# A change to a kernel

A Trainium2 kernel in raw Bass. Each change is traced through the code before it is run; then its result is given, and at the end why.

## The inputs

From the reference program:

~~~python
D_MODEL = 1024
BATCH = 1
SEQ = 512
DEPTH = 1
DEC_BATCH = 8
DEC_SEQ = 1
PAST_LEN = 4096
PAGE_SIZE = 128
SB_HEADS = 8
SB_HEAD_DIM = 64
SB_WIDTH = SB_HEADS * SB_HEAD_DIM
SB_BLOCK = 128
SB_BIAS_HI = -2.0
SB_BIAS_LO = -10.0
GLA_HEADS = 4
GLA_DK = 64
GLA_DV = 128
GLA_KW = GLA_HEADS * GLA_DK
GLA_VW = GLA_HEADS * GLA_DV
GLA_GATE_RANK = 16
GLA_GATE_TAU = 16.0
GLA_CHUNK = 64
PEER_HEADS = 8
PEER_N_KEYS = 128
PEER_N_EXPERTS = PEER_N_KEYS * PEER_N_KEYS
PEER_TOPK = 16
PEER_QDIM = 256
PEER_HALF = PEER_QDIM // 2
PEER_BLOCK = 256
PLE_DIM = 256
RMS_EPS = 1e-6
_IN_SIZES = (SB_WIDTH, SB_WIDTH, SB_WIDTH,
             GLA_KW, GLA_KW, GLA_VW, GLA_VW,
             GLA_GATE_RANK,
             D_MODEL, D_MODEL)
IN_COLS = sum(_IN_SIZES)
_IN_SPLITS = tuple(int(s) for s in np.cumsum(_IN_SIZES)[:-1])
kernel_name = 'hybrid_stickbreak_gla_peer_step'
~~~

The reference program's inputs, by name, type and shape:

~~~text
x_prompt: float32 [1, 512, 1024]
x_sample: float32 [8, 1, 1024]
p_prompt: float32 [1, 1, 512, 256]
p_sample: float32 [1, 8, 1, 256]
cache_k: float32 [1, 320, 128, 8, 64]
cache_v: float32 [1, 320, 128, 8, 64]
state_gla: float32 [1, 8, 4, 64, 128]
page_table: int32 [8, 32]
norm1_g: float32 [1, 1024]
w_in: float32 [1, 1024, 5136]
b_gate: float32 [1, 2, 1024]
qa_norm_g: float32 [1, 64]
ka_norm_g: float32 [1, 64]
sb_bias: float32 [1, 8]
w_alpha: float32 [1, 16, 256]
b_alpha: float32 [1, 256]
ob_norm_g: float32 [1, 128]
w_up_a: float32 [1, 512, 1024]
w_up_b: float32 [1, 512, 1024]
w_o: float32 [1, 1024, 1024]
norm2_g: float32 [1, 1024]
w_peer_q: float32 [1, 1024, 2048]
peer_sub_keys: float32 [1, 8, 2, 128, 128]
expert_u: float32 [1, 16384, 1024]
expert_v: float32 [1, 16384, 1024]
norm3_g: float32 [1, 1024]
w_ple: float32 [1, 256, 1024]
w_ple_gate: float32 [1, 1024, 1024]
~~~

## The kernel

This version passes the check below. Parts that the changes do not touch are left out, as marked.

~~~python
from contextlib import ExitStack
import numpy as np
import concourse.bass as bass
from concourse import mybir
F32 = mybir.dt.float32
U32 = mybir.dt.uint32
I32 = mybir.dt.int32
ALU = mybir.AluOpType
ACT = mybir.ActivationFunctionType
AX = mybir.AxisListType
P = 128
D = 1024
KD = D // P
SEQ = 512
NB = 8
T = SEQ + NB
HALF = T // 2
HALVES = ((0, HALF), (HALF, T))
NT = SEQ // P
ROWS = [P] * NT + [NB]
PASS_COLS = ((0, 2 * P), (2 * P, T))
PASS_TILES = ((0, 1), (2, 3, NT))
H = 8
HD = 64
# ... lines 25 to 27 left out
NCH = SEQ // CHUNK
RANK = 16
TAU = 16.0
PAGES = 32
PAGE_ROW = H * HD
# ... lines 33 to 52 left out
V_AFTER = {2: 2, 3: 3, 5: 4, 6: 5, 7: 6}
KEYS_BANK = (6, 1, 1, 1)
Z_BANKS = ((2, 3, 4), (5, 6, 7))
Y_BANK = 1
Z_PARTS = (((0, 0),), ((1, 0), (3, 384)), ((2, 0),))
Z_AT = {0: 0, 1: 512, 3: 896, 2: 1024}
Z_COLS = 1280
BEHIND_AT = {0: 512, 1: 768}
# ... lines 61 to 66 stand in the diff
EARLY_KEYS = (2, 3, 3, 13)
GATE_KEYS = (4, 4, 4, 4, 4, 4, 2, 0)
V_IN_GATES = {4: ((4, 0), (4, 1)), 5: ((4, 2), (4, 3)), 6: ((4, 4), (4, 5)), 7: ((4, 6), (4, 7))}
V_IN_WO = {0: ((5, 0),), 1: ((5, 1), (5, 2)), 2: ((5, 3), (5, 4)), 3: ((5, 5), (5, 6)), 4: ((5, 7),),
           5: ((6, 0), (6, 1)), 6: ((6, 2), (6, 3)), 7: ((6, 4), (6, 5))}
V_IN_PQ = {0: (6, 6), 1: (7, 0), 2: (7, 2), 3: (7, 4), 4: (7, 6)}
FOLD_WO = {2: 4, 6: 5}
FOLD_PQ = {3: 6, 5: 7}
FIRST_QUERIES, FIRST_LISTS = 10, 7
QUERIES_AT = ({-1: 9, 0: 10, 1: 11, 3: 12, 4: 13, 5: 14, 6: 15},
              {g: j for j, g in enumerate((49, 50, 51, 52, 55, 56, 57, 58, 61, 62, 63, 64, 67, 68, 69, 70))})
# ... lines 78 to 95 left out
S_QA, S_KA, S_QB, S_KB, S_VA, S_VB, S_RB, S_GA, S_GB = 0, 4, 8, 10, 12, 16, 20, 24, 32
S_UP, S_WO, S_PQ, S_END = 40, 48, 56, 72
FRONT = (*range(S_QA, S_KA), *range(S_QB, S_VA), *range(S_VB, S_RB), *range(S_VA, S_VB), *range(S_KA, S_QB), *range(S_RB, S_GA))
# ... lines 99 to 119 left out
def _consts():
    i, j = np.arange(P)[:, None], np.arange(P)[None, :]
    pieces = [
        ("ident", i == j),
        ("mean_head", (i // HD == j // HD) / float(HD)),
# ... lines 125 to 139 left out
        ("chunk_reset", np.broadcast_to(np.arange(SEQ) % CHUNK != 0, (P, SEQ))),
# ... lines 141 to 146 left out
N_CONST = _consts().shape[1] - SEQ
V_G1, V_QG, V_KG, V_BA, V_BG, V_OG, N_VEC = 0, 8, 9, 10, 12, 28, 29
class Steps:
    def __init__(self, eng, own):
        self.eng, self.own, self.count, self.last = eng, own, {}, None
    def also(self, op, *args, signal=None, **kw):
        sem = signal if signal is not None else self.own
        key = sem.name
        self.count[key] = self.count.get(key, 0) + 1
        op(*args, **kw).then_inc(sem, 1)
        self.last = (sem, self.count[key])
# ... lines 158 to 160 left out
    def then(self, op, *args, signal=None, **kw):
        self.settle()
        self.also(op, *args, signal=signal, **kw)
# ... lines 164 to 169 left out
def build(nc, A):
    with ExitStack() as ctx:
        COLS = 53200
        arena = ctx.enter_context(nc.sbuf_tensor("arena", [P, COLS], F32))
        bank = [ctx.enter_context(nc.psum_tensor(f"bank{i}", [P, 512], F32))[:, :] for i in range(8)]
# ... lines 175 to 178 left out
        kept, at = lay(0, [("consts", N_CONST), ("vecs", 32), ("wring", RING_W * 1024)])
        zone1 = at
        first, end1 = lay(zone1, [
            ("qk", 8 * T), ("qkb", 4 * T), ("vab", 5 * 1024), ("cum", 2 * SEQ), ("qt", 2 * SEQ), ("kt", 2 * SEQ),
            ("qe", 2 * SEQ), ("states", 2 * (NCH + 1) * GDV), ("ob_tmp", 3 * T)])
# ... lines 184 to 191 left out
        front2, zone3 = lay(zone2, [("xn", 8 * T), ("srb", 4 * T)])
        back2, end2 = lay(zone2, [("h1B", 3 * D), ("xn2B", 3 * D)])
        assert end2 <= zone3
        front3, zone4 = lay(zone3, [("kdr", 2 * SEQ), ("ob", 4 * T)])
        assert zone4 - zone3 >= max(8 * (2 * P + NB), 2 * D + 2 * T)
        front4, end4 = lay(zone4, [
            ("xT", 8 * T), ("zs", 2048), ("part", 1024), ("kring", RING_K * PAGE_ROW),
            ("vring", RING_V * PAGE_ROW), ("la", 2 * T), ("abT", T), ("pt", NB * PAGES), ("abw", KD * HP // 2), ("alw", 256),
# ... lines 200 to 215 left out
        vecs = view("vecs")
        ident = cst("ident")
        wring = view("wring").rearrange("p (s c) -> p s c", s=RING_W)
        qk = view("qk").rearrange("p (m t) -> p m t", m=8)
# ... lines 220 to 227 left out
        xs_pad = states[:, 4].rearrange("p m e -> p (m e)").rearrange("p (k c) -> p k c", k=KD)
# ... lines 229 to 232 left out
        la_tmp = view("ob_tmp")[:, 0:2 * T]
        tmp = arena[:, tmp_at:end1]
        assert tmp_at >= maps["kt"][0]
        xn = view("xn").rearrange("p (m t) -> p m t", m=8)
        srb = view("srb").rearrange("p (m t) -> p m t", m=4)
        chunk_reset = arena[:, zone3:zone3 + SEQ]
        kdr = view("kdr").rearrange("p (t m c) -> p t m c", t=NT, m=2)
        kd = view("ob")[:, 0:2 * SEQ].rearrange("p (m t) -> p m t", m=2)
        ob = view("ob").rearrange("p (m t) -> p m t", m=4)
        yaT = arena[:, zone3:zone3 + 4 * T].rearrange("p (m t) -> p m t", m=4)
        xT = view("xT").rearrange("p (m t) -> p m t", m=8)
        qbc = view("xT")[:, 0:NB * PAGE_ROW].rearrange("p (b c) -> p b c", b=NB)
# ... lines 245 to 248 left out
        qa_sq = view("vring")[:, 0:2 * T].rearrange("p (u t) -> p u t", u=2)
        qa_std = view("vring")[:, 2 * T:6 * T].rearrange("p (u t) -> p u t", u=4)
# ... lines 251 to 262 left out
        mean_column, eps_column = gsmall[:, 32:33], gsmall[:, 33:34]
# ... lines 264 to 311 left out
        pT = arena[:, zone3 + 2 * D:zone3 + 2 * D + 2 * T].rearrange("p (m t) -> p m t", m=2)
# ... lines 313 to 346 left out
        for j in range(4):
            tile_items(S_QA + j, "qk", j)
# ... lines 349 to 361 left out
        for j in range(4, 8):
            tile_items(S_QA + j, "qk", j)
# ... lines 364 to 372 left out
        consts_landed, reset_landed, table_landed = sem("consts_landed"), sem("reset_landed"), sem("table_landed")
        vecs_landed, sq_dve = sem("vecs_landed"), sem("sq_dve")
        wab_landed, state_landed = sem("wab_landed"), sem("state_landed")
        sq_ready, mean1, std1, xn_ready = sem("sq_ready"), sem("mean1"), sem("std1"), sem("xn_ready")
        proj_ready, proj_taken, kstep = sem("proj_ready"), sem("proj_taken"), sem("kstep")
        qksq, qkmean, qkstd, qk_done = sem("qksq"), sem("qkmean"), sem("qkstd"), sem("qk_done")
        qb_ready, qb_taken, qb_landed, front_set = (sem(n) for n in ("qb_ready", "qb_taken", "qb_landed", "front_set"))
# ... lines 380 to 419 left out
        def slot_free(n):
            if n < FRONT_USES:
                s = FRONT[n]
                if s in ends:
                    return proj_ready, ends[s]
# ... lines 425 to 436 left out
        def page_numbers(engine, first, count):
            return nc.values_load_multi_w_load_instructions(
                page_table[0:1, first:first + count], engines=[engine], min_val=0, max_val=A["cache_k"].shape[0] - 1,
                skip_runtime_bounds_check_because="the entries of the page table are pages of the cache")[1]
        def item_bank(i):
            return bank[i % 6] if i < LATE_ITEM else bank[4 + i % 2]
# ... lines 443 to 450 left out
        def _(sp):
            def stream(a, b):
                for n in range(a, b):
                    if n >= RING_W:
                        sp.wait_ge(*slot_free(n - RING_W))
                    sp.dma_start(wring[:, n % RING_W], A["w_stream"][stream_tile(n)]).then_inc(w_in_slot[n % RING_W], 16)
            for k in range(4):
# ... lines 458 to 464 stand in the diff
            sp.wait_ge(front_set, 4)
            sp.dma_start(abw[:, :, 0:RANK], A["w_ab"]).then_inc(wab_landed, 16)
            for g in range(4):
                sp.dma_start(alw[32 * g:32 * g + RANK], A["w_alpha"]).then_inc(wab_landed, 16)
            sp.dma_start(bias_row, A["sb_bias"].partition_broadcast(P)).then_inc(wab_landed, 16)
            sp.wait_ge(xn_ready, KD + 2)
# ... lines 471 to 476 stand in the diff
            stream(8, 16)
            sp.wait_ge(table_landed, 16)
            read_numbers = {}
            def early_pages(first, end):
                for n in range(first, end):
                    if n % RING_V == 0:
                        read_numbers[n // RING_V] = page_numbers(mybir.EngineType.SP, n, RING_V)
# ... lines 484 to 487 left out
            stream(16, 21)
            sp.wait_ge(proj_taken, LATE_ITEM)
            sp.wait_ge(vs_taken, 2)
            sp.dma_start(A["new_v"][0:SEQ].rearrange("(t p) c -> p t c", p=P), vab[:, 0:NT, 0:512]).then_inc(out_done, 16)
            sp.dma_start(A["new_v"][SEQ:T], vab[0:NB, NT, 0:512]).then_inc(out_done, 16)
            sp.wait_ge(sc_ready, 4)
            sp.dma_start(sstate, A["state"]).then_inc(state_landed, 16)
            stream(21, 22)
            early_pages(RING_V, RING_V + HALF_V)
            stream(22, 23)
            early_pages(RING_V + HALF_V, 2 * RING_V)
            stream(23, FRONT_USES)
# ... lines 500 to 502 left out
            stream(FRONT_USES, FRONT_USES + 1)
            early_pages(3 * RING_V, 4 * RING_V)
            stream(FRONT_USES + 1, FRONT_USES + 2)
            early_pages(4 * RING_V, 5 * RING_V)
            stream(FRONT_USES + 2, FRONT_USES + RING_W)
            sp.wait_ge(qk_done, 8)
            sp.dma_start(A["new_kT"].rearrange("(m p) t -> p m t", p=P), qk[:, 4:8]).then_inc(out_done, 16)
# ... lines 510 to 515 left out
            for m in range(8):
                stream(gate_use(0, m, 0) + RING_W, gate_use(0, m, 0) + 2 * RING_W)
# ... lines 518 to 524 left out
            stream(wo_use(0, 3), pq_use(0, 3))
# ... lines 526 to 546 left out
            stream(pq_use(0, 3), pq_use(0, 8))
            other_first_lists()
            stream(pq_use(0, 8), pq_use(0, 11))
            other_lists(0, 0)
            stream(pq_use(0, 11), pq_use(0, 15))
            other_lists(0, 1)
            stream(pq_use(0, 15), gate_use(1, 0, 0))
            other_lists(0, 2)
            stream(gate_use(1, 0, 0), gate_use(1, 2, 0))
            other_lists(0, 3)
            stream(gate_use(1, 2, 0), gate_use(1, 3, 0))
            other_lists(1, 0)
            stream(gate_use(1, 3, 0), gate_use(1, 5, 0))
            other_lists(1, 1)
            stream(gate_use(1, 5, 0), gate_use(1, 7, 0))
            other_lists(1, 2)
            stream(gate_use(1, 7, 0), wo_use(1, RING_W))
            sp.dma_start(h1B[:, 0:2], A["x_rows"][2 * P:SEQ].rearrange("(t p) c -> p t c", p=P)).then_inc(rows_landed, 16)
            sp.dma_start(h1B[0:NB, 2], A["x_rows"][SEQ:T]).then_inc(rows_landed, 16)
            other_lists(1, 3)
            stream(wo_use(1, RING_W), pq_use(1, RING_W))
# ... lines 568 to 576 left out
            for j in range(16):
                if j + RING_W < 16:
                    stream(pq_use(1, j + RING_W), pq_use(1, j + RING_W + 1))
# ... lines 580 to 593 left out
            for n, (a, b) in enumerate(((0, 4), (4, 6), (6, 8))):
# ... lines 595 to 631 left out
            for q in range(4):
                sp.dma_start(A["y"][SEQ:T, chunk(q)], h1_quarters[group(q)]).then_inc(out_done, 16)
            sp.wait_ge(out_done, 16 * 14)
        @block.gpsimd
        def _(pool):
            c = Steps(pool, pool_steps)
            pool.memset(mean_column, 1.0 / D).then_inc(front_set, 1)
            pool.memset(eps_column, EPS).then_inc(front_set, 1)
            pool.memset(view("abw"), 0.0).then_inc(front_set, 1)
            pool.memset(alw, 0.0).then_inc(front_set, 1)
            pool.memset(xs_pad, 0.0).then_inc(front_set, 1)
# ... lines 643 to 695 left out
                            rows = (expert_sw[:, t % 2] if s % 2 else expert[:, t])[:, first_slot(t, i) + s:first_slot(t, i) + s + 1]
                        pool.indirect_dma_start(gring[:, s, :], None, A["experts"],
                                                bass.IndirectOffsetOnAxis(ap=rows, axis=0)).then_inc(g_landed[s], 16)
        @block.scalar
        def _(act):
            c = Steps(act, act_steps)
            A_ = nc.scalar.activation
# ... lines 703 to 708 stand in the diff
                c.also(A_, out, mean, ACT.Ln, bias=eps_column)
                c.then(A_, out, out, ACT.Exp, scale=-0.5, signal=signal)
            logs_and_exps()
            for half, (a, b) in enumerate(HALVES):
                act.wait_ge(mean1, half + 1)
                inverse_root(view("zs")[:, a:b], bank[6 + half][:, 0:HALF], std1)
            act.wait_ge(consts_landed, 16)
            def take(i):
                kind, j, half = items[i]
                act.wait_ge(proj_ready, i + 1)
                a, b = HALVES[half]
                src = item_bank(i)[:, 0:HALF]
                if kind == "qk":
                    c.also(A_, qk[:, j, a:b], src, ACT.Copy, signal=proj_taken)
                elif kind == "ab":
                    c.also(A_, abT[:, a:b], src, ACT.Copy, signal=proj_taken)
                elif kind == "qkb":
                    c.also(A_, qkb[:, j, a:b], src, ACT.Copy, scale=(GDK ** -0.5 if j < 2 else 1.0), signal=proj_taken)
                elif kind == "alpha":
                    c.also(A_, la[:, j, a:b], src, ACT.Identity, bias=vecs[:, V_BA + j:V_BA + j + 1], signal=proj_taken)
                elif kind in ("va", "vb"):
                    o = 0 if kind == "va" else 512
                    out = vab[:, j, o:o + 512] if j < NT else vs_sums[kind == "va"]
                    c.also(A_, out, item_bank(i), ACT.Copy, signal=proj_taken)
                else:
                    a, b = PASS_COLS[0]
                    c.also(A_, srb[:, j, a:b], item_bank(i)[:, 0:b - a], ACT.Silu, signal=proj_taken)
            def take_sample_rows(n):
                act.wait_ge(vs_ready, n + 1)
                o = (512, 0)[n]
                c.also(A_, vab[0:NB, NT, o:o + 512], bank[6 + n][0:NB, :], ACT.Copy, signal=vs_taken)
# ... lines 740 to 743 left out
            def squares(j):
                if j in (2, 3):
                    act.wait_ge(qkmean, 2 * (j - 1))
                elif j == 7:
                    act.wait_ge(qk_done, 5)
                for half, (a, b) in enumerate(HALVES):
                    if half == 0:
                        c.settle()
                    c.also(A_, norm_buffers(j)[0][:, a:b], qk[:, j, a:b], ACT.Square, signal=qksq)
            def roots(j):
                for half, (a, b) in enumerate(HALVES):
                    act.wait_ge(qkmean, 2 * j + half + 1)
                    inverse_root(norm_buffers(j)[1][:, a:b], bank[6 + half][:, 0:HALF], qkstd)
            def key_root(j, half):
                a, b = HALVES[half]
                act.wait_ge(qkmean, 2 * j + half + 1)
                inverse_root(norm_buffers(j)[1][:, a:b], bank[6][:, 0:HALF], qkstd)
            def take_tile(i):
                take(i)
                take(i + 1)
            def sample_query_roots():
                act.wait_ge(qb_ready, 2)
                c.also(A_, q_gain, bank[5][:, P:2 * P], ACT.Copy)
                for u in range(2):
# ... lines 768 to 780 stand in the diff
            roots(3)
            take(10)
            take(11)
            take_tile(AB_ITEM)
            for i in range(AB_ITEM + 2, VB_ITEM):
                take(i)
            act.wait_ge(la_in, 1)
            c.then(A_, la_tmp, la_tmp, ACT.Exp, scale=-1.0)
            c.then(A_, la_tmp, la_tmp, ACT.Ln, bias=1.0, signal=gla_e)
            for t in range(2):
                take(VB_ITEM + t)
            flat = lambda x: x.rearrange("p m t -> p (m t)")
            act.wait_ge(la_in, 2)
            c.also(A_, flat(qt), flat(kt), ACT.Exp, scale=1.0 / TAU, signal=gla_e)
            c.then(A_, flat(kt), flat(kt), ACT.Exp, scale=-1.0 / TAU, signal=gla_e)
            c.also(A_, flat(kd), flat(kd), ACT.Exp, scale=1.0 / TAU, signal=gla_e)
            c.also(A_, flat(qe), flat(cum), ACT.Exp, scale=1.0 / TAU, signal=gla_e)
            c.also(A_, sample_decay, la[:, :, SEQ:T], ACT.Exp, scale=1.0 / TAU, signal=gla_e)
            for i in range(VB_ITEM + 2, VB_ITEM + 5):
                take(i)
            take_sample_rows(0)
            for i in range(VB_ITEM + 5, LATE_ITEM):
                take(i)
            def two_samples(q):
                return zs[:, 512 * q:512 * q + 512]
            def sample_logs(q):
                act.wait_ge(zb_ready, q + 1)
                c.then(A_, part_l, part_l, ACT.Exp, scale=-1.0)
# ... lines 809 to 812 left out
            def take_v(b):
                act.wait_ge(v_done, b + 1)
                if V_NEXT[b]:
                    c.also(A_, v_cols[:, :, b], bank[V_BANK[b]][:, 0:4], ACT.Copy)
                    c.then(A_, bank[V_BANK[b]][:, :], cst("zero").to_broadcast([P, 512]), ACT.Copy, signal=v_taken)
                else:
                    c.also(A_, v_cols[:, :, b], bank[V_BANK[b]][:, 0:4], ACT.Copy, signal=v_taken)
            def take_rows(u):
                for par in range(2):
# ... lines 822 to 824 left out
                    c.also(A_, dst, src, ACT.Copy, signal=o_taken)
            late = lambda n: take(LATE_ITEM + n)
            for m in range(2):
                act.wait_ge(kd_tr, m + 1)
                c.also(A_, kdr[:, :, m, :], bank[m].rearrange("p (t c) -> p t c", t=NT), ACT.Copy, signal=kd_rows)
# ... lines 830 to 832 left out
            squares(4)
# ... lines 834 to 836 left out
            squares(5)
# ... lines 838 to 843 left out
            squares(6)
# ... lines 845 to 849 left out
            squares(7)
# ... lines 851 to 858 left out
            for par in range(2):
                act.wait_ge(so_ready, par + 1)
                src = bank[par][:, 0:16].rearrange("p (m b) -> p m b", m=2)
                dst = ob[:, :, SEQ:T].rearrange("p (m par) b -> p par m b", par=2)[:, par]
                c.also(A_, dst, src, ACT.Copy, signal=o_taken)
# ... lines 864 to 869 left out
            def ob_root(h):
                for half, (a, b) in enumerate(HALVES):
                    act.wait_ge(ob_mean, 2 * h + half + 1)
                    inverse_root(ob_tmp[:, h % 3, a:b], bank[4 + half][:, 0:HALF], ob_std)
# ... lines 874 to 894 left out
            def head_logs(h):
                _, soft = head_area(h)
                c.then(A_, soft, soft, ACT.Exp, scale=-1.0)
# ... lines 898 to 911 left out
            for h in range(H):
# ... lines 913 to 919 left out
                if h % 2 == 1:
                    act.wait_ge(y_ready, h // 2 + 1)
                    c.also(A_, yaT[:, h // 2, 0:SEQ], bank[Y_BANK][:, :], ACT.Copy, signal=y_taken)
                if h + 2 < H:
                    head_logs(h + 2)
            def gate_sigmoid(p, m, u):
# ... lines 926 to 933 left out
                c.also(A_, gtmp[:, m % 2, u, 0:b - a], bank[4 + u][:, 0:b - a], ACT.Sigmoid, bias=vecs[:, V_BG + j:V_BG + j + 1], signal=gate_taken)
# ... lines 935 to 940 left out
            def second_root(t):
# ... lines 942 to 946 left out
                c.then(A_, ssq[0:R, 5 + t:6 + t], ssq[0:R, t:t + 1], ACT.Sqrt, bias=cst("eps")[0:R], scale=1.0 / D, signal=h_std)
            def x2_columns(t):
# ... lines 949 to 951 left out
                if t < NT:
                    for k2 in range(2):
                        act.wait_ge(x2t_ready, 2 * t + k2 + 1)
                        c.also(A_, xn2T[p][:, 4 * k2:4 * k2 + 4, col:col + P],
                               bank[4 + 2 * (t % 2) + k2].rearrange("p (k c) -> p k c", k=4), ACT.Copy, signal=x2t_taken)
                else:
                    act.wait_ge(x2t_ready, 2 * NT + 1)
                    c.also(A_, xn2T[p][:, :, col:col + NB], bank[4][:, 0:64].rearrange("p (k c) -> p k c", k=8), ACT.Copy, signal=x2t_taken)
            def take_queries(p, j):
# ... lines 961 to 966 left out
                c.also(A_, qp[:, j % 2, 0:b - a], bank[4 + j % 2][:, 0:b - a], ACT.Copy, signal=pq_taken)
            def take_scores(p, j):
# ... lines 969 to 975 left out
                last = A_(s_ring[:, j % RING_S, 0:2 * P], bank[6 + j % 2][:, 0:2 * P], ACT.Copy)
                if p == 1:
                    last = A_(s_ring[0:NB, j % RING_S, 2 * P:3 * P], bank[6 + j % 2][0:NB, 2 * P:3 * P], ACT.Copy)
# ... lines 979 to 1004 left out
            for j in range(FIRST_QUERIES):
                if j in FOLD_PQ:
                    take_v(FOLD_PQ[j])
                if j == 5:
                    c.settle()
                    c.also(A_, yaT[:, :, SEQ:T], v_cols, ACT.Copy, signal=y_taken)
# ... lines 1011 to 1017 left out
            def h2_root(t):
# ... lines 1019 to 1023 left out
                c.then(A_, ssq[0:R, 5 + t:6 + t], ssq[0:R, t:t + 1], ACT.Sqrt, bias=cst("eps")[0:R], scale=1.0 / D, signal=h3_std)
            def x3_half(t, c2):
# ... lines 1026 to 1028 left out
                c.also(A_, columns[:, 4 * c2:4 * c2 + 4, 0:R],
                       bank[banks[c2]][:, 0:4 * R].rearrange("p (k c) -> p k c", k=4), ACT.Copy, signal=x3t_taken)
# ... lines 1031 to 1033 left out
            def ple_sigmoid_half(t, c2):
# ... lines 1035 to 1039 left out
                c.also(A_, rows[0:R, 512 * c2:512 * c2 + 512], bank[banks[c2]][0:R, :], ACT.Sigmoid, scale=rstd2[0:R, 5 + t:6 + t], signal=ple_sig)
# ... lines 1041 to 1070 left out
            def embeddings(g):
                for t, at in enumerate(EMBED_AT):
# ... lines 1073 to 1078 left out
            def slot_weights(t, i, g):
# ... lines 1080 to 1085 left out
                for s in (2 * g, 2 * g + 1):
                    slot = first_slot(t, i) + s
                    weight = sgate[:, s:s + 1] if samples else (gate_sw[:, t % 2] if s % 2 else gate[:, t])[:, slot:slot + 1]
                    last = A_(coef[:, s:s + 1], weight, ACT.Copy, scale=act_g[:, s:s + 1])
# ... lines 1090 to 1092 left out
                for s in (2 * g, 2 * g + 1):
                    rows, mask = (diag[:, s, 0:NB], cst("sample_of")) if samples else (diag[:, s], cst("ident64"))
                    last = A_(rows, mask, ACT.Copy, scale=coef[:, s:s + 1])
# ... lines 1096 to 1116 left out
            c.then(A_, last_std, last_sum, ACT.Sqrt, bias=cst("eps"), scale=1.0 / D, signal=h3_std)
# ... lines 1118 to 1126 left out
            c.also(A_, x3_quarters, bank[6][:, QUARTER:2 * QUARTER], ACT.Copy, signal=x3t_taken)
            act.wait_ge(token_sum, 1)
            c.also(A_, ssq[:, 5 + NT:6 + NT], bank[3][:, 0:1], ACT.Sqrt, bias=cst("eps"), scale=1.0 / D, signal=h3_std)
            ple_sigmoid_half(NT - 1, 1)
            act.wait_ge(xn3_ready, 2 * NT + 3)
            act.wait_ge(ple_ready, 4 * NT + 2)
            c.then(A_, sig_quarters, bank[7][:, 0:QUARTER], ACT.Sigmoid, scale=rstd2[:, 5 + NT:6 + NT], signal=ple_sig)
        @block.vector
        def _(dve):
            c = Steps(dve, dve_steps)
            V = nc.vector
            def absolute(out, x):
# ... lines 1139 to 1160 stand in the diff
                std = qa_std[:, j] if j < 4 else ob_tmp[:, (j - 4) % 3]
                c.then(V.scalar_tensor_tensor, out=qk[:, j], in0=qk[:, j], scalar=vecs[:, gain:gain + 1], in1=std,
                       op0=ALU.mult, op1=ALU.mult, signal=qk_done)
            z4 = zs.rearrange("p (b h g) -> p b g h", b=NB, h=H)
            key_steps = [0]
            def multiply_keys(n):
                i, b = n % K_QUADS, n // (PAGES // QUAD)
                dve.wait_ge(k_landed[i], 16 * QUAD * (n // K_QUADS + 1))
                four = kring[:, QUAD * i:QUAD * i + QUAD]
                V.tensor_tensor(four, four, qbc[:, b:b + 1, :].to_broadcast([P, QUAD, PAGE_ROW]), ALU.mult).then_inc(k_mul, 1)
            def sum_heads(n):
                i, b, first = n % K_QUADS, n // (PAGES // QUAD), PAGES - QUAD - QUAD * (n % (PAGES // QUAD))
                dve.wait_ge(k_mul, n + 1)
                V.tensor_reduce(z4[:, b:b + 1, first:first + QUAD, :].rearrange("p a c h -> p (a c) h"),
                                kring[:, QUAD * i:QUAD * i + QUAD].rearrange("p u (h d) -> p u h d", d=HD), AX.X, ALU.add).then_inc(k_sum, 1)
# ... lines 1176 to 1184 left out
            def scores_bias(q):
# ... lines 1186 to 1189 left out
                brow = bias_row.rearrange("p (b h g) -> p b h g", b=1, g=1).to_broadcast([P, 2, H, PAGES])
                c.also(V.tensor_tensor, zb3, zb3, brow, ALU.add)
                c.then(absolute, part_l, two_samples(q), signal=zb_ready)
            def scores_softplus(q):
                dve.wait_ge(dec_l, q + 1)
                c.also(V.scalar_tensor_tensor, out=part_l, in0=two_samples(q), scalar=0.0, in1=part_l, op0=ALU.max, op1=ALU.add)
                c.then(V.tensor_tensor_scan, part_sum, cst("page_reset"), part_l, 0.0, ALU.mult, ALU.add, signal=dec_sp)
            def scores_argument(q):
                dve.wait_ge(dec_z, q + 1)
                c.also(V.tensor_tensor, two_samples(q), two_samples(q), bank[KEYS_BANK[q]][:, :], ALU.add, signal=dec_arg)
            def own_heads(b):
# ... lines 1201 to 1206 left out
                own = cst("own_head").rearrange("p (h o) -> p h o", o=1).to_broadcast([P, H, HD])
                by_head = lambda x: x.rearrange("p (h d) -> p h d", d=HD)
                c.also(V.tensor_tensor, by_head(v_own[b % 2]), by_head(bank[V_BANK[b]][:, :]), own, ALU.mult, signal=v_masked)
# ... lines 1210 to 1219 left out
            dve.wait_ge(proj_taken, VB_ITEM)
# ... lines 1221 to 1226 left out
            for m in range(2):
                c.also(V.tensor_tensor_scan, cum[:, m], chunk_reset, la[:, m, 0:SEQ], 0.0, ALU.mult, ALU.add)
# ... lines 1229 to 1231 left out
            c.also(V.tensor_tensor, chunks(kt), ch, ch[:, :, CHUNK // 2 - 1:CHUNK // 2].to_broadcast([P, 2 * NCH, CHUNK]), ALU.subtract)
            c.also(V.tensor_tensor, chunks(kd), ch[:, :, CHUNK - 1:CHUNK].to_broadcast([P, 2 * NCH, CHUNK]), ch, ALU.subtract, signal=la_in)
# ... lines 1234 to 1236 left out
            c.also(V.tensor_tensor, kd, kd, qkb[:, 2:4, 0:SEQ], ALU.mult, signal=gla_in)
            c.also(V.tensor_tensor, qt, qt, qkb[:, 0:2, 0:SEQ], ALU.mult)
            c.also(V.tensor_tensor, kt, kt, qkb[:, 2:4, 0:SEQ], ALU.mult, signal=gla_in)
            c.then(V.tensor_tensor, qe, qe, qkb[:, 0:2, 0:SEQ], ALU.mult)
            c.also(V.memset, states[:, 0], 0.0, signal=gla_in)
            keys(12)
            mask4 = cst("gla_mask").rearrange("p (a c) -> p a c", a=1).to_broadcast([P, 4, P])
            def gla_masks(u):
                for par in range(2):
                    dve.wait_ge(sc_ready, 2 * u + par + 1)
                    c.also(V.tensor_tensor, sc_v[:, par], bank[2 + par].rearrange("p (a c) -> p a c", a=4), mask4, ALU.mult, signal=sc_done)
            def gla_states(u):
                dve.wait_ge(u_ready, u + 1)
                for ch4 in range(4):
                    cc = 4 * u + ch4
                    c.settle()
                    for m in range(2):
                        ub = cc % 2
                        ucol = (ch4 // 2 * 2 + m) * P
                        c.also(V.scalar_tensor_tensor, out=states[:, cc + 1, m], in0=states[:, cc, m],
                               scalar=chunk_decay[:, m * NCH + cc:m * NCH + cc + 1], in1=bank[ub][:, ucol:ucol + P],
                               op0=ALU.mult, op1=ALU.add, signal=states_done if (cc in (3, 7) and m == 1) else None)
            def sample_state(b):
                dve.wait_ge(vb_ready, b + 1)
                for par in range(2):
                    rows = slice(64 * par, 64 * par + 64)
                    for m in range(2):
                        v_b = bank[b % 2][rows, (2 * m + par) * GDV:(2 * m + par + 1) * GDV]
                        last = V.scalar_tensor_tensor(out=sstate[rows, b, m], in0=v_b, scalar=qkb[rows, 2 + m, SEQ + b:SEQ + b + 1],
                                                      in1=sstate[rows, b, m], op0=ALU.mult, op1=ALU.add)
# ... lines 1267 to 1284 left out
            dec = sample_decay.rearrange("p m (b o) -> p b m o", o=1).to_broadcast([P, NB, 2, GDV])
            c.then(V.tensor_tensor, sstate, sstate, dec, ALU.mult)
# ... lines 1287 to 1295 left out
            def ob_norm(h):
                dve.wait_ge(ob_std, 2 * (h + 1))
                (a, b), (a2, b2) = PASS_COLS
                c.also(V.scalar_tensor_tensor, out=srb[:, h, a:b], in0=ob[:, h, a:b], scalar=vecs[:, V_OG:V_OG + 1], in1=srb[:, h, a:b],
                       op0=ALU.mult, op1=ALU.mult)
                c.also(V.scalar_tensor_tensor, out=srb[:, h, a2:b2], in0=ob[:, h, a2:b2], scalar=vecs[:, V_OG:V_OG + 1],
                       in1=ob_tmp[:, h % 3, a2:b2], op0=ALU.mult, op1=ALU.mult)
                c.then(V.tensor_tensor, srb[:, h, a:b], srb[:, h, a:b], ob_tmp[:, h % 3, a:b], ALU.mult, signal=yb_ready)
# ... lines 1304 to 1308 left out
            for h in range(H):
# ... lines 1310 to 1313 left out
                c.also(V.tensor_tensor, soft, logits, soft, ALU.add, signal=att_sp)
                behind_1, behind_0 = logits[:, BEHIND_AT[1]:BEHIND_AT[1] + P], logits[:, BEHIND_AT[0]:BEHIND_AT[0] + 2 * P]
                c.then(V.tensor_tensor, behind_1, soft[:, Z_AT[2] + P:Z_AT[2] + 2 * P], soft[:, Z_AT[3]:Z_AT[3] + P], ALU.add)
                c.then(V.tensor_tensor, behind_0[:, 0:P], soft[:, Z_AT[1] + P:Z_AT[1] + 2 * P], soft[:, Z_AT[2]:Z_AT[2] + P], ALU.add)
                c.also(V.tensor_tensor, behind_0[:, P:2 * P], soft[:, Z_AT[1] + 2 * P:Z_AT[1] + 3 * P], behind_1, ALU.add, signal=att_sp)
# ... lines 1319 to 1325 left out
            def mix_rows(p, m):
# ... lines 1327 to 1332 left out
                c.also(V.tensor_tensor, gates[:, 0], gates[:, 0], bank[6][:, 0:b - a], ALU.mult, signal=up_taken)
                c.also(V.tensor_tensor, gates[:, 1], gates[:, 1], bank[7][:, 0:b - a], ALU.mult, signal=up_taken)
                c.then(V.tensor_tensor, mix[:, m, 0:b - a], gates[:, 0], gates[:, 1], ALU.add, signal=mix_ready)
            def add_rows(p, half):
                dve.wait_ge(rows_landed, 16 if p == 0 else 48)
                for n, t in enumerate(PASS_TILES[p]):
# ... lines 1339 to 1341 left out
                    c.also(V.tensor_tensor, hh, hh, bank[wo_bank(p, half, n)][0:R, :], ALU.add, signal=wo_taken)
            def second_norm(p):
                dve.wait_ge(second_landed, 32)
                for t in PASS_TILES[p]:
# ... lines 1346 to 1348 left out
                    c.then(V.scalar_tensor_tensor, out=xn2row(t)[0:R], in0=h1row(t)[0:R], scalar=rstd2[0:R, t:t + 1], in1=g2[0:R],
                           op0=ALU.mult, op1=ALU.mult, signal=xn2_ready)
# ... lines 1351 to 1405 left out
            def select_end(t, heads, exped, done):
# ... lines 1407 to 1413 left out
                c.also(V.tensor_reduce, den[0:R, heads], top[0:R, 1, heads], AX.X, ALU.add)
                c.then(V.reciprocal, den[0:R, heads], den[0:R, heads])
                c.then(V.tensor_tensor, gate[0:R, t, slots].rearrange("p (h k) -> p h k", h=each), top[0:R, 1, heads],
                       den[0:R, heads].rearrange("p (h o) -> p h o", o=1).to_broadcast([R, each, TOPK]), ALU.mult, signal=done)
# ... lines 1418 to 1477 left out
            def residual(t):
                dve.wait_ge(g_used, 64 * t + 4 * rounds_of(t) + 4)
                for n, part in enumerate((0, 2)):
                    c.settle()
                    for c2 in range(2):
                        hh = h1row(t)[:, 512 * c2:512 * c2 + 512]
                        c.also(V.tensor_tensor, hh, hh, bank[part + c2][:, :], ALU.add, signal=h2_ready if c2 and n == 1 else None)
            def third_norm(t):
                R = ROWS[t]
                dve.wait_ge(late_landed, 96)
                c.then(V.tensor_tensor, xn2row(t)[0:R], h1row(t)[0:R], g3[0:R], ALU.mult, signal=xn3_ready)
                dve.wait_ge(h3_std, t + 1)
                c.also(V.reciprocal, rstd2[0:R, 5 + t:6 + t], ssq[0:R, 5 + t:6 + t], signal=xn3_ready)
            def embed(t):
# ... lines 1492 to 1494 left out
                for c2 in range(2):
                    dve.wait_ge(ple_ready, embedding_made(t, c2))
                    ff = rows[0:R, 512 * c2:512 * c2 + 512]
                    c.also(V.tensor_tensor, ff, ff, bank[banks[c2]][0:R, :], ALU.mult)
                c.then(V.tensor_tensor, h1row(t)[0:R], h1row(t)[0:R], rows[0:R], ALU.add, signal=y_out)
            def rb_rows(m):
# ... lines 1501 to 1503 left out
                c.also(V.tensor_tensor, silu, silu, bank[4 + m % 2][:, 0:b - a], ALU.mult)
                c.then(V.tensor_tensor, srb[:, m, a:b], srb[:, m, a:b], silu, ALU.mult, signal=rb_done)
# ... lines 1506 to 1530 left out
            def embeddings(g):
                for t, at in enumerate(EMBED_AT):
# ... lines 1533 to 1536 left out
            def slot_dots(t, i, s):
                dve.wait_ge(g_landed[s], 16 * (t * ROUNDS + i + 1))
                x_rows = sx if is_sample_round(t, i) else xsw[:, t % 2] if s % 2 else xn2row(t)
                last = V.tensor_tensor_reduce(gring[:, s, 0:D], gring[:, s, 0:D], x_rows, 1.0, 0.0,
                                              ALU.mult, ALU.add, dot[:, s:s + 1])
                if s % 2 == 1:
                    last.then_inc(dots, 1)
            def quarter_tables():
                c.also(V.tensor_tensor, one_group, cst("ident64")[:, 0:PAGE_COLS], cst("ident64")[:, PAGE_COLS:HP], ALU.add)
# ... lines 1546 to 1548 left out
                c.then(V.tensor_copy, same_token.rearrange("p (q t) -> p q t", q=4),
                       one_group.rearrange("p (q t) -> p q t", q=1).to_broadcast([P, 4, PAGE_COLS]), signal=quarters_set)
# ... lines 1551 to 1568 left out
            for c2, cols in enumerate(last_cols):
                c.then(V.tensor_tensor, last_h[:, cols], last_h[:, cols], bank[c2][:, :], ALU.add)
                c.then(V.tensor_tensor, last_h[:, cols], last_h[:, cols], bank[2 + c2][:, :], ALU.add, signal=h2_ready if c2 else None)
                c.then(V.tensor_tensor, last_row[:, cols], last_h[:, cols], g3[:, cols], ALU.mult, signal=xn3_ready)
            def last_embed(c2):
# ... lines 1574 to 1576 left out
                c.also(V.tensor_tensor, fin[:, cols], fin[:, cols], bank[embedding_banks(NT - 1)[c2]][:, :], ALU.mult)
                c.then(V.tensor_tensor, last_h[:, cols], last_h[:, cols], fin[:, cols], ALU.add, signal=y_out)
# ... lines 1579 to 1591 left out
            c.also(V.tensor_tensor, h1_quarters, h1_quarters, bank[6][:, 0:QUARTER], ALU.add, signal=h2_ready)
            c.then(V.tensor_tensor, xn3_quarters, h1_quarters, g3_quarters, ALU.mult, signal=xn3_ready)
            dve.wait_ge(h3_std, NT + 1)
            c.also(V.reciprocal, rstd2[:, 5 + NT:6 + NT], ssq[:, 5 + NT:6 + NT], signal=xn3_ready)
            last_embed(1)
            dve.wait_ge(ple_sig, 2 * NT + 1)
            dve.wait_ge(ple_ready, 4 * (NT - 1) + 3)
            c.also(V.tensor_tensor, sig_quarters, sig_quarters, bank[7][:, QUARTER:2 * QUARTER], ALU.mult)
            c.then(V.tensor_tensor, h1_quarters, h1_quarters, sig_quarters, ALU.add, signal=y_out)
        @block.tensor
        def _(pe):
# ... lines 1603 to 1615 stand in the diff
            def item(i):
                if i >= LATE_ITEM + 2:
                    pe.wait_ge(proj_taken, i - 1)
                elif i >= LATE_ITEM:
                    pe.wait_ge(proj_taken, LATE_ITEM)
                elif i >= 6:
                    pe.wait_ge(proj_taken, i - 5)
                return item_bank(i)
            made_items = [0]
            def project_half(s, half, cols=None):
                w = weights(FRONT.index(s)).rearrange("p (k c) -> p k c", k=KD)
# ... lines 1627 to 1636 stand in the diff
                    project_half(s, half)
            def head_means(j):
                pe.wait_ge(qksq, 2 * (j + 1))
                if j >= 1:
                    pe.wait_ge(qkstd, 2 * j)
                if j == 4:
                    pe.wait_ge(qb_taken, 1)
                sq = qa_sq[:, j % 2] if j < 4 else ob_tmp[:, (j - 4) % 3]
                for half, (a, b) in enumerate(HALVES):
                    mm(bank[6 + half][:, 0:HALF], cst("mean_head"), sq[:, a:b], start=True, stop=True).then_inc(qkmean, 1)
            def key_mean(j, half):
                a, b = HALVES[half]
                pe.wait_ge(qksq, 2 * (j + 1))
                pe.wait_ge(qkstd, 2 * j + half)
# ... lines 1651 to 1658 stand in the diff
                    for j in range(4):
# ... lines 1660 to 1668 stand in the diff
                project_half(S_QA + j, 1)
                if j >= 1:
                    head_means(j - 1)
            project(S_QB)
            head_means(3)
            project_half(S_QB + 1, 0)
            project_half(S_QB + 1, 1)
            pe.wait_ge(wab_landed, 96)
            for a, b in HALVES:
                out = item(made_items[0])[:, 0:HALF]
                made_items[0] += 1
                for k in range(KD):
                    rows = slice(32 * (k % 4), 32 * (k % 4) + 32)
                    last = mm(out[rows], abw[:, k], xn[:, k, a:b], start=(k < 4), stop=(k >= 4), skip_group_check=True)
                last.then_inc(proj_ready, 1)
            for j in range(2, 4):
                project(S_QB + j)
            pe.wait_ge(proj_taken, AB_ITEM + 2)
            for m in range(2):
                for a, b in HALVES:
                    mm(item(made_items[0])[:, 0:HALF], alw[:, m * P:m * P + P], abT[:, a:b], start=True, stop=True).then_inc(proj_ready, 1)
                    made_items[0] += 1
            def fold_samples(n):
                i = VB_ITEM + 5 * n + 4
                pe.wait_ge(proj_taken, i + 1)
# ... lines 1694 to 1697 left out
            pe.wait_ge(xn_ready, KD + 1)
            for s0 in (S_VB, S_VA):
                for q in range(4):
                    w = weights(FRONT.index(s0 + q)).rearrange("p (k c) -> p k c", k=2)
                    for t in range(NT):
                        out = item(made_items[0] + t) if q == 0 else bank[(made_items[0] + t) % 6]
                        for kk in range(2):
                            k = 2 * q + kk
                            last = mm(out[:, :], xn[:, k, t * P:t * P + P], w[:, kk], start=(k == 0), stop=(k == KD - 1))
                        if q == 3:
                            last.then_inc(proj_ready, 1)
                    if q % 2 == 1:
                        out = item(made_items[0] + NT) if q == 1 else bank[(made_items[0] + NT) % 6]
                        for k in range(2 * q - 2, 2 * q + 2):
                            rows = slice(32 * (k % 4), 32 * (k % 4) + 32)
                            wk = weights(FRONT.index(s0 + k // 2)).rearrange("p (k c) -> p k c", k=2)[:, k % 2]
                            last = mm(out[rows], xs_pad[:, k], wk, start=(k < 4), stop=(k >= 4), skip_group_check=True)
                            if k in (2 * q - 1, 3):
                                last.then_inc(kstep, 1)
                            elif k == KD - 1:
                                last.then_inc(proj_ready, 1)
                    if s0 == S_VA and q == 0:
                        fold_samples(0)
                made_items[0] += 5
# ... lines 1722 to 1729 left out
            zrow = cst("zero").to_broadcast([P, 512])
            def v_page(b, n, group):
                slot, landed, count = value_slot(b * PAGES + n)
                pe.wait_ge(landed, count)
# ... lines 1734 to 1753 left out
            pe.wait_ge(proj_taken, LATE_ITEM)
# ... lines 1755 to 1810 left out
            def sample_values(b):
# ... lines 1812 to 1816 left out
                mm(bank[b % 2][:, :], ident[0:NB, b:b + 1].to_broadcast([NB, P]), vab[0:NB, NT, 512:1024], start=True, stop=True).then_inc(vb_ready, 1)
# ... lines 1818 to 1862 left out
            pe.wait_ge(proj_taken, N_ITEMS)
            pe.wait_ge(o_taken, 6)
            for h in range(GH):
# ... lines 1866 to 1868 left out
                for half, (a, b) in enumerate(HALVES):
                    mm(bank[4 + half][:, 0:HALF], wide("mean_gdv"), ob_tmp[:, h % 3, a:b], start=True, stop=True).then_inc(ob_mean, 1)
# ... lines 1871 to 2185 left out
def kernel(x_prompt, x_sample, p_prompt, p_sample, cache_k, cache_v, state_gla, page_table, norm1_g, w_in, b_gate,
# ... lines 2187 to 2207 left out
    vecs = np.concatenate([
# ... lines 2209 to 2246 left out
    sp = r["gla_prompt_out"].reshape(2, GDK, 2, GDV).transpose(2, 0, 1, 3).reshape(1, 1, GH, GDK, GDV)
# ... lines 2248 to 2250 left out
~~~

## The check

Each version is built for the chip and then run in the instruction-level simulator with its race detector on. The run must end, and the outputs must be finite and agree with the reference within bounds. A version can fail by a data race, a semaphore race, a deadlock, NaN or inf, wrong values, a read of memory that it has not written, or a refusal by the build. The simulator fills memory that was never written with NaN and refuses most reads of bytes that still belong to an earlier tile.

## Change 1, to the kernel above

~~~diff
--- before.py
+++ after.py
@@ -61,6 +61,7 @@
 FOLD_AT = {1: 1, 4: 2}
 PAGES_BESIDE = {0: 2, 1: 2, 3: 0, 2: 0}
 HALF_HD = 32
+RAW_ITEMS = 4
 V_IN_HEADS = (((1, 7),), ((2, 0), (2, 1), (2, 2)), ((2, 3), (2, 4)), ((2, 5), (2, 6), (2, 7)), ((3, 0), (3, 1)),
               ((3, 2), (3, 3)), ((3, 4), (3, 5)), ((3, 6), (3, 7)))
 HEAD_KEYS = (4, 4, 4, 3, 3, 3, 3, 2)
@@ -458,7 +459,9 @@
                 sp.dma_start(xT[:, 2 * k:2 * k + 2], A["xT"][:, 2 * k:2 * k + 2]).then_inc(x_landed[k], 16)
                 if k == 0:
                     sp.dma_start(vecs[:, 0:N_VEC], A["vecs"]).then_inc(vecs_landed, 16)
-            stream(0, 2)
+                elif k == 1:
+                    stream(0, 1)
+            stream(1, 2)
             sp.dma_start(view("consts"), A["consts"][:, 0:N_CONST]).then_inc(consts_landed, 16)
             stream(2, 3)
             sp.dma_start(last_q_weights, A["w_stream"][S_QA + 3]).then_inc(qb_landed, 16)
@@ -471,6 +474,7 @@
             for j in range(4):
                 sp.dma_start(scratch_q[:, P * j:P * j + P], q_rows[PAGE_COLS * j:PAGE_COLS * j + NB]).then_inc(qb_landed, 16)
             sp.wait_ge(qb_landed, 16 + 64)
+            sp.wait_ge(proj_ready, RAW_ITEMS)
             sp.dma_start(view("xT")[:, 0:NB * PAGE_ROW], scratch_q.rearrange("b c -> (b c)").partition_broadcast(P)).then_inc(qb_landed, 16)
             stream(3, 8)
             sp.dma_start(chunk_reset, A["consts"][:, N_CONST:N_CONST + SEQ]).then_inc(reset_landed, 16)
@@ -703,6 +707,8 @@
             for k in range(0, KD, 2):
                 act.wait_ge(x_landed[k // 2], 16)
                 c.also(A_, qk[:, k], xT[:, k], ACT.Square, signal=sq_ready)
+                act.wait_ge(vecs_landed, 16)
+                c.then(A_, xT[:, k], xT[:, k], ACT.Copy, scale=vecs[:, V_G1 + k:V_G1 + k + 1], signal=sq_ready)
             act.wait_ge(front_set, 2)
             logs_and_exps = lambda: act.preload_act_table_set("natural_log_exp_and_others")
             def inverse_root(out, mean, signal):
@@ -768,13 +774,14 @@
                     c.also(A_, q_dump[:, head_part(u)], bank[5][:, head_part(u)], ACT.Square, accum_out=q_root[:, u:u + 1])
                 c.then(A_, q_root, q_root, ACT.Ln, bias=eps_column, scale=1.0 / HD)
                 c.then(A_, q_root, q_root, ACT.Exp, scale=-0.5, signal=qb_taken)
-            act.wait_ge(xn_ready, KD)
             for j in range(4):
-                take(2 * j)
+                if 2 * j >= RAW_ITEMS:
+                    take_tile(2 * j)
+                else:
+                    act.wait_ge(proj_taken, 2 * j + 2)
+                squares(j)
                 if j == 0:
                     sample_query_roots()
-                take(2 * j + 1)
-                squares(j)
                 if j >= 1:
                     roots(j - 1)
             take_tile(8)
@@ -1139,22 +1146,34 @@
                 return V.scalar_tensor_tensor(out=out, in0=x, scalar=-1.0, in1=x, op0=ALU.mult, op1=ALU.max)
             for k in range(1, KD, 2):
                 dve.wait_ge(x_landed[k // 2], 16)
-                c.also(V.tensor_tensor, qk[:, k], xT[:, k], xT[:, k], ALU.mult, signal=sq_dve)
-            dve.wait_ge(vecs_landed, 16)
+                c.also(V.tensor_tensor, qk[:, k], xT[:, k], xT[:, k], ALU.mult)
+                dve.wait_ge(sq_ready, k)
+                c.then(V.tensor_tensor, qk[:, k], qk[:, k], qk[:, k - 1], ALU.add, signal=sq_dve)
+                dve.wait_ge(vecs_landed, 16)
+                c.also(V.tensor_scalar, xT[:, k], xT[:, k], vecs[:, V_G1 + k:V_G1 + k + 1], None, ALU.mult, signal=sq_dve)
+            c.also(V.tensor_scalar, vecs[:, V_QG:V_QG + 1], vecs[:, V_QG:V_QG + 1], HD ** -0.5, None, ALU.mult, signal=qb_ready)
             rstd = view("zs")[:, 0:T]
             dve.wait_ge(std1, 2)
+            dve.wait_ge(front_set, 5)
+            c.also(V.tensor_tensor, xs_pad[:, :, 0:NB], xT[:, :, SEQ:T],
+                   rstd[:, SEQ:T].rearrange("p (k b) -> p k b", k=1).to_broadcast([P, KD, NB]), ALU.mult, signal=xn_ready)
+            def take_raw(i):
+                dve.wait_ge(proj_ready, i + 1)
+                a, b = HALVES[i % 2]
+                c.also(V.tensor_tensor, qk[:, i // 2, a:b], item_bank(i)[:, 0:HALF], rstd[:, a:b], ALU.mult, signal=proj_taken)
+            for i in range(2):
+                take_raw(i)
             for k in range(KD):
-                c.also(V.scalar_tensor_tensor, out=xn[:, k], in0=xT[:, k], scalar=vecs[:, V_G1 + k:V_G1 + k + 1], in1=rstd,
-                       op0=ALU.mult, op1=ALU.mult, signal=xn_ready)
-            dve.wait_ge(front_set, 5)
-            c.then(V.tensor_copy, xs_pad[:, :, 0:NB], xn[:, :, SEQ:T], signal=xn_ready)
-            dve.wait_ge(consts_landed, 16)
-            c.also(V.tensor_scalar, vecs[:, V_QG:V_QG + 1], vecs[:, V_QG:V_QG + 1], HD ** -0.5, None, ALU.mult, signal=qb_ready)
+                if k == 6:
+                    take_raw(2)
+                c.also(V.tensor_tensor, xn[:, k], xT[:, k], rstd, ALU.mult, signal=xn_ready)
             dve.sem_inc(k_sum, K_QUADS)
             dve.wait_ge(qb_taken, 1)
             for u in range(2):
                 c.also(V.scalar_tensor_tensor, out=q_rows[:, head_part(u)], in0=bank[5][:, head_part(u)], scalar=q_root[:, u:u + 1],
                        in1=q_gain[:, head_part(u)], op0=ALU.mult, op1=ALU.mult, signal=xn_ready if u else None)
+            take_raw(3)
+            dve.wait_ge(consts_landed, 16)
             def head_norm(j):
                 gain = V_QG if j < 4 else V_KG
                 dve.wait_ge(qkstd, 2 * (j + 1))
@@ -1603,13 +1622,6 @@
             mm, tr = nc.tensor.matmul, nc.tensor.transpose
             wide = lambda name: cst(name).to_broadcast([P, P])
             pe.wait_ge(front_set, 2)
-            for k in range(KD):
-                pe.wait_ge(sq_dve if k % 2 else sq_ready, k // 2 + 1)
-                for half, (a, b) in enumerate(HALVES):
-                    last = mm(bank[6 + half][:, 0:HALF], mean_column.to_broadcast([P, P]), qk[:, k, a:b], start=(k == 0), stop=(k == KD - 1))
-                    if k == KD - 1:
-                        last.then_inc(mean1, 1)
-            pe.wait_ge(consts_landed, 16)
             def weights(n):
                 pe.wait_ge(w_in_slot[n % RING_W], 16 * (n // RING_W + 1))
                 return wring[:, n % RING_W]
@@ -1627,10 +1639,11 @@
                 a, b = cols or HALVES[half]
                 out = item(made_items[0])[:, 0:b - a]
                 made_items[0] += 1
+                x = xT if made_items[0] <= RAW_ITEMS else xn
                 for k in range(KD):
-                    if s == S_QA and half == 0:
-                        pe.wait_ge(xn_ready, k + 1)
-                    last = mm(out, w[:, k], xn[:, k, a:b], start=(k == 0), stop=(k == KD - 1))
+                    if made_items[0] == RAW_ITEMS + 1:
+                        pe.wait_ge(xn_ready, k + 2)
+                    last = mm(out, w[:, k], x[:, k, a:b], start=(k == 0), stop=(k == KD - 1))
                 last.then_inc(proj_ready, 1)
             def project(s):
                 for half in range(2):
@@ -1651,8 +1664,9 @@
                 mm(bank[6][:, 0:HALF], cst("mean_head"), ob_tmp[:, (j - 4) % 3, a:b], start=True, stop=True).then_inc(qkmean, 1)
             def sample_queries():
                 pe.wait_ge(qb_ready, 1)
+                pe.wait_ge(consts_landed, 16)
                 mm(bank[5][:, P:2 * P], vecs[:, V_QG:V_QG + 1].to_broadcast([P, P]), ident, start=True, stop=True)
-                pe.wait_ge(xn_ready, KD + 1)
+                pe.wait_ge(xn_ready, 1)
                 pe.wait_ge(qb_landed, 16)
                 tiles = [(weights(j) if j < 3 else last_q_weights).rearrange("p (k c) -> p k c", k=KD) for j in range(4)]
                 for k in range(KD):
@@ -1660,9 +1674,26 @@
                         last = mm(bank[5][PAGE_COLS * j:PAGE_COLS * j + PAGE_COLS, 0:P], xs_pad[:, k], tiles[j][:, k],
                                   start=(k == 0), stop=(k == KD - 1), skip_group_check=True)
                 last.then_inc(qb_ready, 1)
-            for j in range(4):
+            def first_item():
+                w = weights(0).rearrange("p (k c) -> p k c", k=KD)
+                made_items[0] = 2
+                for k in range(1, KD, 2):
+                    pe.wait_ge(sq_dve, k)
+                    for half, (a, b) in enumerate(HALVES):
+                        last = mm(bank[6 + half][:, 0:HALF], mean_column.to_broadcast([P, P]), qk[:, k, a:b], start=(k == 1), stop=(k == KD - 1))
+                        if k == KD - 1:
+                            last.then_inc(mean1, 1)
+                    pe.wait_ge(sq_ready, k + 1)
+                    pe.wait_ge(sq_dve, k + 1)
+                    for half, (a, b) in enumerate(HALVES):
+                        for kk in (k - 1, k):
+                            last = mm(item_bank(half)[:, 0:HALF], w[:, kk], xT[:, kk, a:b], start=(kk == 0), stop=(kk == KD - 1))
+                        if k == KD - 1:
+                            last.then_inc(proj_ready, 1)
+            first_item()
+            for j in range(1, 4):
                 project_half(S_QA + j, 0)
-                if j == 0:
+                if j == 1:
                     sample_queries()
                 elif j == 2:
                     pe.wait_ge(xn_ready, KD + 2)
~~~

### Trace

1. The hunks in order.
- `RAW_ITEMS = 4`.
- SP loads weight tile 0 after the second xT piece.
- SP waits `proj_ready` 4 before broadcasting query rows over xT.
- ACT scales even xT columns in place by `vecs`, adding a second `sq_ready` increment per column.
- ACT no longer takes items 0 to 3. It waits on `proj_taken` instead.
- DVE adds square pairs, scales odd xT columns, scales V_QG early, writes `xs_pad` from xT, takes items 0 to 3 through `take_raw` (banks 0 to 3, into qk) and forms xn without the gain.
- PE drops the old mean loop and its consts wait. Items 0 to 3 read xT, item 4 waits `xn_ready` at k + 2, and `first_item` interleaves means (banks 6 and 7) with items 0 and 1.

2. Weight order on SP. Tiles 0, 1 and 2 are still issued once each on their own slots, so `weights(0)` waits a count that arrives. `wait_ge(proj_ready, 4)` needs PE items 0 to 3, which use tiles 0 and 1 and, through `sample_queries`, tile 2 and `last_q_weights`. All of these are issued earlier on SP. PE's item 3 needs nothing from the broadcast, so no cycle forms here.

3. Overwriting xT. The broadcast fills columns 0 to 4095 of xT. PE's readers end with `proj_ready` 4. DVE's xn reads precede the q_rows product that brings `xn_ready` to 10, which SP awaits. That closes the overwrite.

4. Counts of `sq_ready`: Square then Copy give 1, 2 for k=0, 3, 4 for k=2, and 7, 8 for k=6. DVE's `wait_ge(sq_ready, k)` at k=1, 3, 7 asks for 1, 3, 7, the Square of column k-1. PE asks for k+1 = 2, 4, 8, the Copy. `sq_dve` likewise gives 1, 2 at k=1 and 7, 8 at k=7, and PE asks for k and then k+1. Counts agree. On ACT, `c.then` settles on the Square before the in-place Copy.

5. The mean. Squares use unscaled x: DVE's product reads `xT[:, k]`, then `c.then` settles on that product before `tensor_scalar` rewrites the column. The pairs cover all eight columns, with start at k=1 and stop at k=7. The values are right. Banks 0, 1, 6 and 7 hold separate groups, so no start flag clears another group's bits.

6. Does `xs_pad` read finished xT columns? It reads all eight columns at 512 to 519, after `std1` 2 and `front_set` 5. Column 6 comes from ACT's Copy, which stands before the Ln and Exp pairs in ACT's queue. The Trainium skill calls that queue strict FIFO, and the second Exp raises `std1`. Column 5 is covered: the settle at k=7 waits on a DVE instruction behind it.

Column 7 is written by DVE's own last `c.also(V.tensor_scalar, xT[:, k], ...)`, raising `sq_dve` to 8. No settle follows, because V_QG scaling and `xs_pad` are both `c.also`. Does `std1` cover it? PE at k=7 waits `sq_dve` 7, issues both mean matmuls (raising `mean1`), and only then waits `sq_dve` 8. So `mean1` and `std1` follow from `sq_dve` 7 alone.

The read of `xT[:, 7, 512:520]` is therefore ordered after its write only by DVE program order. The page "VectorE: DVE Perf Modes" of the Trainium skill says the drain does not make a same-engine read-after-write safe, and that a semaphore or one intervening DVE op removes the measured staleness. V_QG scaling does intervene, so silicon may be right, but no semaphore orders the pair. The replaced code used `c.then` for its `xs_pad` copy. This stays open as a probable race.

7. The later xn products read column 7 too. Before them `take_raw(0)` waits `proj_ready` 1, which PE raises after its `sq_dve` 8 wait. Those reads are ordered.

8. `take_raw` writes qk columns that held squares. `std1` 2 implies both last mean matmuls, so PE has finished reading qk. Banks 0 to 3 are read after `proj_ready` i+1. One PSUM input and one SBUF input are legal on DVE.

9. `xn_ready`: `xs_pad` gives 1, xn[k] gives k+2, and q_rows gives 10. PE waits k+2 on item 4 (`made_items[0] == 5`), `sample_queries` waits 1, SP waits 10 and the later PE wait asks for 9. All agree.

10. Deadlock across DVE, ACT and PE. ACT at j=0 waits `proj_taken` 2, squares, then waits `qb_ready` 2. PE makes item 2, then `sample_queries`, which needs `qb_ready` 1 and `xn_ready` 1, both available. `qb_taken` releases DVE's q_rows, then `take_raw(3)` waits `proj_ready` 4 from PE's next half. ACT at j=1 waits `proj_taken` 4. PE's `head_means(0)` needs `qksq` 2, given at j=0. No cycle. Item 5 reuses bank 5 only after the wait on `xn_ready` 10, so the sample queries are already consumed.

11. Now `proj_taken` has two producers. DVE raises it to 4, and ACT starts at take(4), after its own wait for 4. The increments are ordered, so no semaphore race appears for PE's waits.

But `Steps.also` keeps its count per Steps object: `self.count[key] = self.count.get(key, 0) + 1`, starting from an empty dict, and records `self.last = (sem, self.count[key])`. On ACT, take(4) records (`proj_taken`, 1) and take(5) records (`proj_taken`, 2), while the semaphore really goes to 5 and 6. Before the change ACT produced items 0 to 3 as well, and the recorded counts matched.

12. Following that to a reader: at j=2, `take_tile(4)` issues Copies into `qk[:, 2, 0:260]` and `qk[:, 2, 260:520]`. Then `squares(2)` waits `qkmean` 2, produced by `head_means(0)`, which has no link to these Copies. It then calls `c.settle()`. The body of settle is among the left-out lines; its use with `self.last` shows a wait on that pair. That wait is `proj_taken` >= 2, and the semaphore is already at least 4.

The settle passes at once. Square half 0 reads `qk[:, 2, 0:260]` while take(4)'s Copy is ordered only by ACT's queue, and Square half 1 reads what take(5) wrote in the same way. At j=3 the recorded count is 4 against a true 8, with the same result. Does any other wait supply the order? PE's projections do not wait for these takes before raising `qkmean` 2. Nothing closes it.

13. Remaining: `sample_queries` now waits consts itself before `ident`, DVE waits consts before `head_norm`, and V_QG is scaled after `vecs_landed`. ACT reads only the gain columns of `vecs` meanwhile. The scalar operands are [P,1] fp32, legal on both engines.

14. Weighing: the arithmetic and the cross-engine counts hold, and no hang was found. Two same-engine hazards remain. The first met is the `xs_pad` read of xT column 7. The firmer one is ACT's settle on a `proj_taken` count four too low, leaving Square's reads of qk unordered after their Copies. FIFO execution probably leaves the numbers right, so the race detector is the expected reporter. The doubt is whether it accepts queue order on one engine, against which the kernel's habitual settles speak. The forecast is a data race.

Verdict before the run: it fails with a data race (chance of passing: 14 in 100).

### Result

The version failed with a data race.

~~~text
RaceCondition: Single-core race (core 0)
READ(arena) without proper synchronization with prior op WRITE(arena) which is DVE instruction #12, but this READ is only synchronized with DVE instructions through #11.
Prior Instruction I-9753 : DVE TensorScalarPtr wait:S[vecs_landed]>=16 out=[dt.float32@arena_set+36790:[[53200, 128], [1, 520]]] in=[dt.float32@arena_set+36790:[[53200, 128], [1, 520]], dt.float32@arena_set+1389:[[53200, 128], [1, 1]]] op0=AluOpType.mult reverse0=False op1=AluOpType.bypass reverse1=False apply_transpose=False is_tensor_scalar_addr=False is_scalar_tensor_tensor=False is_tensor_tensor_scan=False negate_second_output=False  update:S[sq_dve]++1
Current Instruction I-9757 : DVE TensorTensor wait:S[front_set]>=5 out=[dt.float32@arena_set+20966:[[53200, 128], [32, 8], [1, 8]]] in=[dt.float32@arena_set+33662:[[53200, 128], [520, 8], [1, 8]], dt.float32@arena_set+37822:[[53200, 128], [0, 8], [1, 8]]] op=AluOpType.mult  update:S[xn_ready]++1
~~~

## Trying a fix

Step 6 found this fault: I-9757 (`xs_pad`) reads column 7 (36790 = 33662 + 6·520 + 8) written by I-9753, DVE #12, synchronized only through #11. `c.then` supplies the missing wait. Steps 11 and 12 found ACT's `proj_taken` count four low; seeding it with `RAW_ITEMS` mends that.

~~~diff
--- before.py
+++ after.py
@@ -775,4 +775,5 @@
                 c.then(A_, q_root, q_root, ACT.Ln, bias=eps_column, scale=1.0 / HD)
                 c.then(A_, q_root, q_root, ACT.Exp, scale=-0.5, signal=qb_taken)
+            c.count[proj_taken.name] = RAW_ITEMS
             for j in range(4):
                 if 2 * j >= RAW_ITEMS:
@@ -1156,5 +1157,5 @@
             dve.wait_ge(std1, 2)
             dve.wait_ge(front_set, 5)
-            c.also(V.tensor_tensor, xs_pad[:, :, 0:NB], xT[:, :, SEQ:T],
+            c.then(V.tensor_tensor, xs_pad[:, :, 0:NB], xT[:, :, SEQ:T],
                    rstd[:, SEQ:T].rearrange("p (k b) -> p k b", k=1).to_broadcast([P, KD, NB]), ALU.mult, signal=xn_ready)
             def take_raw(i):
~~~

The `xs_pad` product now waits `qb_ready` 1 from the V_QG scaling, the DVE instruction behind #12; PE raises `qb_ready` to 2 only after its own wait for 1, so the count is sound. ACT's settles in `squares(2)` and `squares(3)` ask for `proj_taken` 6 and 8, which its own takes reach. The remaining risk is left-out code: the body of `settle`, and buffers that `squares(0)`, now ahead of the sample query roots, may share with them. Chance of passing: 80 in 100.

The patched version passed the check.

The run confirms that the two edits together pass; the patched version was not run on a chip. The patch cures the fault. The settle waits for the V_QG scaling, one instruction behind the rewrite; a wait for `sq_dve` at `KD` would name the write itself. The body of `settle` is left out, so the seeding of ACT's count rests on a guess, and no run tested it alone.

## Why change 1 failed

The rule, from the message, is that DVE's queue order is not synchronization: a read needs an explicit drain, or a wait that reaches the write or a later compute instruction of that engine. Before the change DVE only read xT, and `c.then` settled the `xs_pad` copy on the last xn product.

On a chip the Trainium skill's page "VectorE: DVE Perf Modes" calls a same-engine read-after-write unsafe without a semaphore, but says one intervening DVE op removed the measured staleness. The V_QG scaling and a long wait on `std1` intervene, so harm is unclear.

The trace in hindsight. Step 6 decided it. Step 14 ranked it first met, but called the ACT count "firmer"; the message names only the DVE pair. Step 12's ACT fault rests on the left-out body of settle; the patched version corrects the recorded count with `c.count[proj_taken.name] = RAW_ITEMS`, but no run shows whether the low count alone would have failed.

Step 4's counts hold, and so does step 12's "the recorded count is 4 against a true 8". The result settles step 14's doubt: DVE queue order is not accepted.

To carry over. When a change rewrites an operand in place and a later instruction on the same engine reads all of it, check that an explicit drain stands between them, or that some wait reaches the last rewrite's own increment or that of a later compute instruction on that engine; a wait derived from an earlier count of that semaphore does not.
